# A change to a kernel

A Trainium2 kernel in Tile for eight cores. Each change is traced through the code before it is run; then its result is given, and at the end why.

## The inputs

From the reference program:

~~~python
D_MODEL = 1024
BATCH = 1
SEQ = 256
DEPTH = 2
GRID_W = 64
CTX_LEN = 256
EPS = 1e-6
ROPE_THETA = 10000.0
Q_BLOCK = 128
N_MOD = 6
CHUNK = 128
A_GROUPS = 4
A_WIDTH = 512
A_HEAD = A_WIDTH // A_GROUPS
B_WIDTH = 512
POOL_WINDOWS = (2, 4, 8, 16)
B_GROUP = B_WIDTH // len(POOL_WINDOWS)
AB_IN = 2 * A_WIDTH + B_WIDTH
AB_OUT = A_WIDTH + B_WIDTH
HEAD_DIM = 64
C_HEADS = 8
C_KV_HEADS = 2
C_Q = C_HEADS * HEAD_DIM
C_KV = C_KV_HEADS * HEAD_DIM
D_HEADS = 8
D_NOPE = 64
D_ROPE = 32
D_V = 64
Q_RANK = 384
KV_RANK = 256
OFF_KC = C_Q
OFF_VC = OFF_KC + C_KV
OFF_CQ = OFF_VC + C_KV
OFF_CKV = OFF_CQ + Q_RANK
OFF_KR = OFF_CKV + KV_RANK
CD_IN = OFF_KR + D_ROPE
CD_OUT = C_HEADS * HEAD_DIM + D_HEADS * D_V
D_FF = 2816
N_EXPERTS = 8
TOP_K = 2
D_FF_EXPERT = 2816
kernel_name = "hybrid_diffusion_prefix_trunk"
_drawn_inputs = setup_float32
def setup_float32(seed: int = 0) -> dict:
    key = jax.random.key(0)
    ks = iter(jax.random.split(key, 32))
    n_even = (DEPTH + 1) // 2
    n_odd = DEPTH // 2
    D = D_MODEL
    def nrm(shape, scale):
        return scale * jax.random.normal(next(ks), shape, jnp.float32)
    def gain(shape):
        return 1.0 + 0.1 * jax.random.normal(next(ks), shape, jnp.float32)
    return {
        "x": nrm((BATCH, SEQ, D), 1.0),
        "c": nrm((BATCH, D), 1.0),
        "ctx": nrm((BATCH, CTX_LEN, D), 1.0),
        "c_ctx": nrm((D,), 1.0),
        "ada_w": nrm((DEPTH, D, N_MOD * D), D ** -0.5),
        "ada_b": nrm((DEPTH, N_MOD * D), 0.02),
        "ab_w_in": nrm((n_even, D, AB_IN), D ** -0.5),
        "a_v_gain": gain((n_even, A_WIDTH)),
        "a_w_s": nrm((n_even, A_GROUPS, CHUNK, CHUNK), CHUNK ** -0.5),
        "a_b_s": gain((n_even, A_GROUPS, CHUNK)),
        "b_w_pool": nrm((n_even, len(POOL_WINDOWS), B_GROUP, B_GROUP), B_GROUP ** -0.5),
        "b_scale": gain((n_even, B_WIDTH)),
        "ab_w_out": nrm((n_even, AB_OUT, D), AB_OUT ** -0.5),
        "ffn_w_gate": nrm((n_even, D, D_FF), D ** -0.5),
        "ffn_w_up": nrm((n_even, D, D_FF), D ** -0.5),
        "ffn_w_down": nrm((n_even, D_FF, D), D_FF ** -0.5),
        "cd_w_in": nrm((n_odd, D, CD_IN), D ** -0.5),
        "c_q_gain": gain((n_odd, HEAD_DIM)),
        "c_k_gain": gain((n_odd, HEAD_DIM)),
        "d_cq_gain": gain((n_odd, Q_RANK)),
        "d_ckv_gain": gain((n_odd, KV_RANK)),
        "d_w_uq": nrm((n_odd, Q_RANK, D_HEADS * (D_NOPE + D_ROPE)), Q_RANK ** -0.5),
        "d_w_ukv": nrm((n_odd, KV_RANK, D_HEADS * (D_NOPE + D_V)), KV_RANK ** -0.5),
        "cd_w_out": nrm((n_odd, CD_OUT, D), CD_OUT ** -0.5),
        "moe_router": nrm((n_odd, D, N_EXPERTS), D ** -0.5),
        "moe_w_gate": nrm((n_odd, N_EXPERTS, D, D_FF_EXPERT), D ** -0.5),
        "moe_w_up": nrm((n_odd, N_EXPERTS, D, D_FF_EXPERT), D ** -0.5),
        "moe_w_down": nrm((n_odd, N_EXPERTS, D_FF_EXPERT, D), D_FF_EXPERT ** -0.5),
        "final_gain": gain((D,)),
    }
def setup_float32(seed=0):
    import zlib
    import numpy as np
    out = dict(_drawn_inputs(seed))
    spreads = {}
    factors = {'c_q_gain': 8.0, 'c_k_gain': 7.016, 'd_cq_gain': 3.794}
    for name, (base, spread) in spreads.items():
        noise = np.random.default_rng([zlib.crc32(name.encode()), seed]).standard_normal(out[name].shape)
        drawn = base * np.exp(spread * noise) if base else spread * noise
        out[name] = __import__('jax').numpy.asarray(drawn.astype(out[name].dtype))
    for name, factor in factors.items():
        out[name] = (out[name] * factor).astype(out[name].dtype)
    return out
def setup_inputs():
    return {k: jnp.asarray(v).astype(jnp.bfloat16) for k, v in setup_float32(0).items()}
~~~

## The kernel

This version passes the check below. Parts that the changes do not touch are left out, as marked.

~~~python
import numpy as np
import concourse.bass as bass
from concourse import mybir
BF = mybir.dt.bfloat16
F32 = mybir.dt.float32
H = mybir.dt.float16
I32 = mybir.dt.int32
ACT = mybir.ActivationFunctionType
OP = mybir.AluOpType
AX = mybir.AxisListType
G = [list(range(8))]
A8 = ("core_a", "core_b", "hbm")
EPS = 1e-6
NE = 8
FS = 352
MT = [(0, 128), (128, 128), (256, 96)]
MX = [0, 128, 224]
def input_shard_spec():
    return {
        "ada_w": (None, None, A8),
        "ada_b": (None, A8),
        "a_w_s": (None, None, ("core_b", "hbm"), None),
# ... lines 23 to 27 left out
        "moe_w_up": (None, None, None, A8),
        "moe_w_down": (None, None, A8, None),
    }
def _pool_table():
    t = np.zeros((8, 96, 4, 64), np.float32)
    for r in range(8):
        s = min(max(32 * r - 8, 0), 208)
        for g, w in enumerate((2, 4, 8, 16)):
            for i in range(32):
# ... lines 37 to 42 left out
                for v in range(2):
                    t[r, 48 * v + pos - s, g, 32 * v + i] -= 1.0
    return t
def _rope(rot):
    ax = rot // 2
    t = np.arange(256)
    inv = 10000.0 ** (-np.arange(0, ax, 2, dtype=np.float32) / ax)
    ang = np.concatenate([(t // 64)[:, None] * inv, (t % 64)[:, None] * inv], -1).astype(np.float32)
    return np.cos(ang), np.sin(ang)
def _rope_table():
    out = np.zeros((8, 64, 192), np.float32)
    cc, sc = _rope(64)
    cd, sd = _rope(32)
    for r in range(8):
        sl = slice(32 * r, 32 * r + 32)
        out[r, :32, 0:64] = np.concatenate([cc[sl], cc[sl]], 1)
        out[r, :32, 64:128] = np.concatenate([-sc[sl], sc[sl]], 1)
# ... lines 60 to 62 left out
        out[r, 32:, 128:160] = 1.0
    return out
def kernel(tc, ins, outs):
    nc = tc.nc
    V, S, T, P = nc.vector, nc.scalar, nc.tensor, nc.gpsimd
# ... lines 68 to 72 left out
    def sbpool(name, **kw):
        p = tc.sbuf_pool(name=name, bufs=1, **kw)
        es.append(p)
        return p.__enter__()
    wp = sbpool("wts")
    pers = sbpool("pers")
    cur = [pers]
    def phase(name):
        if cur[0] is not pers:
            es.pop().__exit__(None, None, None)
        cur[0] = sbpool(name, reuse_waits="tile") if name else pers
    psp = tc.psum_pool(name="ps", bufs=8)
    pp = psp.__enter__()
    def bank(dt=F32):
        return pp.tile([128, 512 if dt == F32 else 1024], dt, name="bank", tag="bank")
    PERS = set("cm zero iota1 iotaf eps dum xc s16a s16b vrow rtb gqk rtr ident triu onesD ones1 ct cth sil silf vec mine0 mine1 mt0 mt1 mods0 mods1 "
               "sc1_0 sc2_0 sc1_1 sc2_1 xT tmp sq hN rb h2 h1 rtf hb hm lg top nv0 ex".split())
    nrs = [0]
    def table(f, src=None):
        return S.activation(dum[:], eps[0:1, 0:1] if src is None else src, f, bias=eps[0:1, 0:1], scale=0.0)
    def rsq(dst, src, after=None):
        nrs[0] += 1
        t = at(list(dst.shape), F32, f"rsq{nrs[0]}")
        i = S.activation(t[:], src, ACT.Sqrt, bias=eps[0:dst.shape[0], 0:1])
        if after is not None:
            tc.add_manual_dep(i.ins, after.ins.name, NOSYNC, reason="table order")
        V.reciprocal(dst, t[:])
    def wt(shape, off, name, dt=BF):
        return wp.tile(shape, dt, name=name, tag=name, offset=off)
    def at(shape, dt, name, **kw):
        return (pers if name in PERS else cur[0]).tile(shape, dt, name=name, tag=name, **kw)
# ... lines 104 to 111 left out
    NOSYNC = mybir.DependencyInfo(mybir.DependencyClass.NoSync, mybir.DependencyReason.DATA)
    SYNC = mybir.DependencyInfo(mybir.DependencyClass.Sync, mybir.DependencyReason.DATA)
    gate = [None]
    depth = [2]
    def ldw(out, in_):
        i = ld(out=out, in_=in_)
        if gate[0] is not None:
            tc.add_manual_dep(i.ins, gate[0].ins.name, SYNC, reason="bulk load behind the exchange")
        if len(bulk) >= depth[0]:
            tc.add_manual_dep(i.ins, bulk[-depth[0]].ins.name, SYNC, reason="bulk load depth")
        bulk.append(i)
    def lds(out, in_):
        i = ld(out=out, in_=in_)
        tc.add_manual_dep(i.ins, bulk[-1].ins.name, NOSYNC, reason="small load behind the bulk load")
    xd, cd_ = ins["x"], ins["ctx"]
    vrow = at([96, 128], BF, "vrow")
    def lds2(out, in_):
        lds(out, in_)
    la = nc.scalar.dma_start
    GU = 11328
    DN = 6144
    w_ada0 = wt([128, 8, 768], 40960, "w_ada0")
    w_in = [wt([128, 8, 512], 8192 * i, f"w_in{i}") for i in range(3)]
    w_out = wt([128, 8, 1024], 24576, "w_out")
    w_fg = wt([128, 8, FS], 5 * GU, "w_fg")
    w_fu = wt([128, 8, FS], 5 * GU + 5632, "w_fu")
    w_fd = wt([128, 3, 1024], 6 * GU, "w_fd")
    w_ada1 = wt([128, 8, 768], 6 * GU + DN, "w_ada1")
# ... lines 140 to 143 left out
    def kp(src):
        return src.rearrange("(k p) n -> p k n", p=128)
    ada = ins["ada_w"]
    cm = at([128, 256], H, "cm")
# ... lines 148 to 150 left out
    def rows(p):
        return nc.s_assert_within(32 * p - 8 + 8 * ((7 - p) // 7) - 8 * (p // 7), 0, 208), nc.s_assert_within(128 * (p // 4), 0, 128)
    def own(p):
        return nc.s_assert_within(8 - 8 * ((7 - p) // 7) + 8 * (p // 7), 0, 16)
    def vload(a, b, src, q=nc.sync.dma_start):
        q(out=vrow[a:b, :], in_=src.rearrange("(k p) -> k p", p=128))
# ... lines 157 to 161 left out
    ld(out=cm[:], in_=c_mat[:])
    ldw(out=w_ada0[:, 0:4, :], in_=kp(ada[0, 0:512, :]))
    gpid = nc.gpsimd.partition_id()
    chunks = ((ld, pid, xd, tx), (nc.gpsimd.dma_start, gpid, cd_, tcx))
    for q, p, src, tt in chunks:
        q(out=tt[:], in_=src[0, bass.ds(rows(p)[1], 128), :])
    ldw(out=w_ada0[:, 4:8, :], in_=kp(ada[0, 512:1024, :]))
    for v, (q, p, src, tt) in enumerate(chunks):
        q(out=th[48 * v:48 * v + 48, :], in_=src[0, bass.ds(rows(p)[0], 48), :])
    win = ins["ab_w_in"]
    def ld_in(i):
        for h in range(2):
            ldw(out=w_in[i][:, 4 * h:4 * h + 4, :], in_=kp(win[0, 512 * h:512 * h + 512, 512 * i:512 * i + 512]))
    w_gu = [wt([128, 16 * FS], e * GU, f"w_gu{e}") for e in range(NE)]
    w_dn = [wt([128, 3, 1024], 8 * GU + e * DN, f"w_dn{e}") for e in range(NE)]
    def ld_down(dst, src):
        ldw(out=dst[:, 0:2, :], in_=src[0:256, :].rearrange("(m p) n -> p m n", p=128))
        ldw(out=dst[0:96, 2, :], in_=src[256:352, :])
    def ld_gu(es_, parts=(0, 1)):
        for e in es_:
            for a in parts:
                nm = ("moe_w_gate", "moe_w_up")[a]
                ldw(out=w_gu[e][:, 8 * FS * a:8 * FS * a + 8 * FS].rearrange("p (k n) -> p k n", k=8), in_=kp(ins[nm][0, e]))
    ld_in(1)
    idh = cm[:, 0:128]
# ... lines 187 to 219 left out
    def warm(n, after, bk_=None):
        ps = bank() if bk_ is None else bk_
        for i in range(n):
            m_ = T.matmul(ps[:], zero[:], iotaf[:], start=True, stop=True)
            tc.add_manual_dep(m_.ins, after.ins.name, SYNC, reason="clock keep-alive")
    mis = []
    def ada_mods(l, w):
# ... lines 227 to 236 left out
        mi = V.tensor_add(m[:], pv[:, :, 0:2], t[:])
        mis.append(mi)
        every = at([128, 8, 12], F32, f"mods{l}")
        gather(every[:], m[:].rearrange("p i v -> p (i v)"), "R p f -> S p R f", src=mi)
        M = every[:].rearrange("p r (i v) -> p (r i) v", v=2)
# ... lines 242 to 244 left out
        V.tensor_scalar_add(sc2[:], M[:, 32:40, :], 1.0)
        return dict(sh1=M[:, 0:8, :], sc1=sc1, g1=M[:, 16:24, :], sh2=M[:, 24:32, :], sc2=sc2, g2=M[:, 40:48, :])
    def xchg(out, in_, src=None, **kw):
        with tc.collective(replica_groups=G, shared_outs=[out], sems=1) as cc:
            (recv,) = cc.sems
            inc = cc.remote_dma_broadcast_einops(out, in_, remote_sem=recv, **kw)
            gate[0] = src or cc.last_trigger
            cc.wait_inc(recv, inc, acquire=[out])
    def xchg2(outs_, ins_, src=None, **kw):
        with tc.collective(replica_groups=G, shared_outs=[o[:] for o in outs_], sems=2) as cc:
            incs = [cc.remote_dma_broadcast_einops(o[:], i, remote_sem=r, **kw) for o, i, r in zip(outs_, ins_, cc.sems)]
            gate[0] = src or cc.last_trigger
            for o, r, n in zip(outs_, cc.sems, incs):
                cc.wait_inc(r, n, acquire=[o[:]])
    def gather(out, in_, pat, src=None, **kw):
        xchg(out, in_, src, repeat=pat, **kw)
    def a2a(out, in_, src=None, pat="R p S f -> S p R f"):
        xchg(out, in_, src, rearrange=pat)
# ... lines 263 to 266 left out
    def msq(i):
        t, n = tiles[i]
        return S.activation(junk[0:n, :], t[0:n, :], ACT.Square, scale=1.0 / 32, accum_out=ms[0:n, i:i + 1])
    msq(0)
    msq(1)
# ... lines 272 to 280 left out
    pt = at([96, 4, 64], H, "pt")
    lds(pt[:], c_pool[bass.ds(pid, 1), :, :, :].rearrange("a p g t -> (a p) g t"))
    bsb = at([128, 4, 32], BF, "bsb")
    lds(bsb[:], ins["a_b_s"][0:1].flatten().partition_broadcast(128).rearrange("a (g p) -> a g p", g=4))
# ... lines 285 to 287 left out
    for h in range(2):
        ldw(out=w_out[:, 4 * h:4 * h + 4, :], in_=kp(wo[0, 512 * h:512 * h + 512, :]))
    ldw(out=w_fg[:], in_=kp(ins["ffn_w_gate"][0]))
    ldw(out=w_fu[:], in_=kp(ins["ffn_w_up"][0]))
    ld_down(w_fd, ins["ffn_w_down"][0])
    V.tensor_copy(triu[:], cm[:, 128:256])
    hCH = [at([128, 8, 128], H, "hC0"), at([128, 8, 128], H, "hC1"), at([128, 8, 96], H, "hH")]
    def token_t(i):
# ... lines 296 to 298 left out
        tc.add_manual_dep(ti.ins, mis[0].ins.name, NOSYNC, reason="modulation vectors first")
# ... lines 300 to 303 left out
        if i:
            S.copy(out=hCH[i][:], in_=pv[:, :, 0:n])
        else:
            V.tensor_copy(hCH[i][:], pv[:, :, 0:n])
    token_t(0)
# ... lines 309 to 318 left out
    V.tensor_copy(xT[:].rearrange("p k (v t) -> p k v t", v=2),
                  pv[:, :, 0:96].rearrange("p k (v t) -> p k v t", v=2)[:, :, :, bass.ds(own(nc.vector.partition_id()), 32)])
    hH = hCH[2][:].rearrange("p k (v t) -> p k v t", v=2)
    def mod1(ap, k, v, eng):
        sc, sh = m0["sc1"][:, k, v:v + 1], m0["sh1"][:, k, v:v + 1]
        if eng == 2:
            P.tensor_scalar(ap, ap, sc, sh, OP.mult, OP.add)
        elif eng:
            S.activation(ap, ap, ACT.Identity, bias=sh, scale=sc)
        else:
            V.tensor_scalar(ap, ap, sc, sh, OP.mult, OP.add)
    for v in range(2):
# ... lines 331 to 346 left out
    for g in range(4):
        for k in range(8):
            T.matmul(pu[:, g, :], w_in[0][:, k, 128 * g:128 * g + 128], hH[:, k, :, bass.ds(oT_, 32)], start=(k == 0), stop=(k == 7), skip_group_check=True)
    ug = at([128, 4, 64], F32, "ug")
    ugi = S.activation(ug[:], pu, ACT.Gelu)
# ... lines 352 to 364 left out
    zb = at([96, 512], H, "zb")
    S.copy(out=zb[:], in_=psz[0:96, :])
    cat = at([128, 8, 64], H, "cat")
    psp_ = bank()
# ... lines 369 to 371 left out
    pool_t = at([128, 4, 64], H, "pool_t")
    S.copy(out=pool_t[:], in_=ppv)
    wsv = at([128, 2, 4, 32], H, "wsv")
    for v in range(2):
# ... lines 376 to 391 left out
    def vb(a):
        return a.unsqueeze(3).to_broadcast([128, 8, 2, 32])
    def v4(a):
        return a.rearrange("p k (v t) -> p k v t", v=2)
    last = [None]
    sq = at([128, 8, 64], BF, "sq")
# ... lines 398 to 400 left out
    def resid(pss_, g, n=64, sc=None, st=None, np_=4, out=None, sh=None, wm=(0, 0)):
        st = bank() if st is None else st
        w = 8 // np_
        def bc(a, q):
            if n == 64:
                return a[:, q, :].unsqueeze(3).to_broadcast([128, q.stop - q.start, 2, 32])
            return a[:, q, 0:1].to_broadcast([128, q.stop - q.start, 32])
        def v4(a, q):
            return a[:, q, 0:n].rearrange("p k (v t) -> p k v t", v=2) if n == 64 else a[:, q, 0:n]
        for h in range(0, 8, w):
            q = slice(h, h + w)
            pv = pss_[h // 4][:, 0:4 * n].rearrange("p (k t) -> p k t", k=4)
            z = slice(h % 4, h % 4 + w)
            V.tensor_mul(v4(tmp, q), v4(pv, z), bc(g, q))
            last[0] = V.tensor_add(xT[:, q, 0:n], xT[:, q, 0:n], tmp[:, q, 0:n])
            si = S.activation(sq[:, q, 0:n], xT[:, q, 0:n], ACT.Square)
            for k in range(h, h + w):
                T.matmul(st[:, 0:n], onesD[:], sq[:, k, 0:n], start=(k == 0), stop=(k == 7))
            if wm[h // 4] and h % 4 == 4 - w:
                warm(wm[h // 4], si)
        V.tensor_mul(v4(xc, slice(0, 8)), v4(xT, slice(0, 8)), bc(sc, slice(0, 8)))
        rsq(rb[:, 0:n], st[:, 0:n])
        for h in (0, 4):
            q = slice(h, h + 4)
            last[0] = V.tensor_mul(hN[:, q, 0:n], xc[:, q, 0:n], rb[:, 0:n].unsqueeze(1).to_broadcast([128, 4, n]))
            if sh is not None:
                last[0] = V.tensor_add(v4(hN if out is None else out, q), v4(hN, q), bc(sh, q))
    pm2 = [bank(), bank()]
    for b_ in pm2:
# ... lines 430 to 435 left out
    resid(pm2, m0["g1"], 64, m0["sc2"], out=h2, sh=m0["sh2"], wm=(0, 9))
    table(ACT.Silu, rb[0:1, 0:1])
    warm(4, last[0])
    phase("ph_ffn")
    H2 = [at([128, 8, 256], H, f"H2{h}") for h in range(2)]
    xchg2(H2, [h2[:, 4 * h:4 * h + 4, :].rearrange("p k t -> p (k t)") for h in range(2)], src=last[0], repeat="R p f -> S p R f")
    ldw(out=w_ada1[:], in_=kp(ada[1]))
    for h in range(2):
        ldw(out=w_cd[:, 4 * h:4 * h + 4, :], in_=kp(ins["cd_w_in"][0, 512 * h:512 * h + 512, :]))
    ldw(out=w_uq[:], in_=kp(ins["d_w_uq"][0]))
    ldw(out=w_ukv[:], in_=kp(ins["d_w_ukv"][0]))
    vload(64, 72, ins["final_gain"][:], lds2)
    vload(72, 75, ins["d_cq_gain"][0, :], lds2)
    vload(75, 77, ins["d_ckv_gain"][0, :], lds2)
    rtb = at([64, 192], F32, "rtb")
    lds(rtb[:], c_rope[bass.ds(pid, 1), :, :].rearrange("a p t -> (a p) t"))
    gqk = at([64, 4, 64], BF, "gqk")
    for i, nm in enumerate(("c_q_gain", "c_k_gain")):
# ... lines 454 to 462 left out
    for m, (o, n) in enumerate(MT):
        pg, pu_ = bank(), bank()
        for w, ps in ((w_fg, pg), (w_fu, pu_)):
            for k in range(8):
                T.matmul(ps[0:n, :], w[:, k, o:o + n], H2v[k // 4][:, :, k % 4, :], start=(k == 0), stop=(k == 7))
        S.activation(sg[0:n, :], pg[0:n, :], ACT.Silu)
        V.tensor_mul(fact[0:n, m, :], sg[0:n, :], pu_[0:n, :])
    table(ACT.Sqrt, fact[0:1, 2, 0:1])
# ... lines 471 to 474 left out
    for hf in range(2):
        for j in range(4 * hf, 4 * hf + 4):
# ... lines 477 to 480 left out
            if j % 2:
                pi = S.copy(out=part[hf][:, :, j % 4, :], in_=src)
            else:
                V.tensor_copy(part[hf][:, :, j % 4, :], src)
    xchg2(fr, [p[:].rearrange("p s j t -> p s (j t)") for p in part], src=pi, rearrange="R p S f -> S p R f")
    co = ins["cd_w_out"][0]
    ldw(out=w_co[0:64, :, :], in_=co[0:512, :].rearrange("(r p) n -> p r n", p=64))
    ldw(out=w_co[64:128, :, :], in_=co[512:1024, :].rearrange("(r p) n -> p r n", p=64))
    ld_gu(range(0, 2))
    for hf in range(2):
        ps = bank()
        for r in range(8):
            T.matmul(ps[:, 0:256], idh, fr[hf][:, r, :], start=(r == 0), stop=(r == 7))
        psf.append(ps)
        if hf == 0:
            warm(3, pi)
# ... lines 497 to 509 left out
    tc.add_manual_dep(ci.ins, last[0].ins.name, NOSYNC, reason="late load")
    zp = []
    for a, b in ((1152, 1440), (768, 1152), (512, 768), (0, 512)):
        ps = bank()
        for k in range(8 if a else 4):
            T.matmul(ps[0:64, 0:b - a], h1[:, k, :], w_cd[:, k, a:b], start=(k == 0), stop=(k == 7))
        zp.append(ps)
    zA, zB, zC, zD = [z[0:64, :] for z in zp]
    pk = at([64, 8, 448], H, "pk")
# ... lines 519 to 527 left out
    S.activation(cn[:, 384:640], zA[:, 0:256], ACT.Copy, scale=st1[:, 11:12])
    S.copy(out=krs[:], in_=zA[:, 256:288])
    zn = at([64, 10, 64], H, "zn")
    sqr = at([64, 10, 64], H, "sqr")
    qi = [None]
    def qk_norm(z, a, b):
        qi[0] = S.activation(sqz[:, a:b, :], z, ACT.Square, scale=0.125)
        V.tensor_reduce(st1[:, a:b], sqz[:, a:b], AX.X, OP.add)
        rsq(st1[:, a:b], st1[:, a:b])
        V.tensor_mul(zn[:, a:b], z, st1[:, a:b].unsqueeze(2).to_broadcast([64, b - a, 64]))
        V.tensor_mul(sqr[:, a:b, 0:32], zn[:, a:b, 32:64], tabs[:, 1, a:b, 0:32])
        V.tensor_mul(sqr[:, a:b, 32:64], zn[:, a:b, 0:32], tabs[:, 1, a:b, 32:64])
        V.tensor_mul(zn[:, a:b], zn[:, a:b], tabs[:, 0, a:b])
# ... lines 541 to 552 left out
    for a in range(2):
        ps = bank()
        for k in range(3):
            T.matmul(ps[0:64, 0:384], cnT[:, k, :], w_uq[:, k, 384 * a:384 * a + 384], start=(k == 0), stop=(k == 2))
        qd.append(ps[0:64, 0:384].rearrange("p (h d) -> p h d", d=96))
    kvp = []
    for a in range(2):
        ps = bank()
        for k in range(2):
            T.matmul(ps[0:64, :], cnT[:, 3 + k, :], w_ukv[:, k, 512 * a:512 * a + 512], start=(k == 0), stop=(k == 1))
        kvp.append(ps[0:64, :].rearrange("p (h d) -> p h d", h=4))
    krr = at([64, 2, 32], F32, "krr")
    P.tensor_mul(krr[:, 0, 0:16], krs[:, 16:32], rtb[:, 160:176])
# ... lines 566 to 569 left out
    ai = V.tensor_add(pk[:, :, 0:64], zn[:, 0:8], sqr[:, 0:8])
    ci = S.copy(out=pk[:, :, 128:192].rearrange("p (a b) d -> p a b d", a=2),
           in_=zC[:, 128:256].rearrange("p (a d) -> p a d", a=2).unsqueeze(2).to_broadcast([64, 2, 4, 64]))
    tc.add_manual_dep(ci.ins, qi[0].ins.name, NOSYNC, reason="norms first")
    qr = at([64, 8, 2, 32], F32, "qr")
    qs = at([64, 8, 32], F32, "qs")
    def rt(a, b):
        return rtb[:, a:b].unsqueeze(1).to_broadcast([64, 8, b - a])
    for a in range(2):
        q4 = slice(4 * a, 4 * a + 4)
        S.copy(out=qs[:, q4], in_=qd[a][:, :, 64:96])
        S.copy(out=pk[:, q4, 192:256], in_=qd[a][:, :, 0:64])
    P.tensor_mul(qr[:, :, 0, 0:16], qs[:, :, 16:32], rt(160, 176))
    P.tensor_mul(qr[:, :, 0, 16:32], qs[:, :, 0:16], rt(176, 192))
    P.tensor_mul(qr[:, :, 1, :], qs[:], rt(128, 160))
    ri_ = V.tensor_add(pk[:, :, 256:288], qr[:, :, 0, :], qr[:, :, 1, :])
    tc.add_manual_dep(ri_.ins, ai.ins.name, NOSYNC, reason="last on the path")
    for a in range(2):
        q4 = slice(4 * a, 4 * a + 4)
        S.copy(out=pk[:, q4, 384:448], in_=kvp[a][:, :, 64:128])
        pi = S.copy(out=pk[:, q4, 288:352], in_=kvp[a][:, :, 0:64])
    rk = at([64, 8, 448], H, "rk")
    ti = table(ACT.Exp, pk[0:1, 7, 288:289])
    a2a(rk[:], pk[:], src=ri_)
    warm(8, pi)
    ld_gu([2, 3])
    ld_gu([4], [0])
    v2 = at([128, 4, 128], H, "v2")
    for i, vo in enumerate((128, 384)):
        for b in range(2):
            P.tensor_copy(v2[64 * b:64 * b + 64, :, 64 * i:64 * i + 64], rk[:].rearrange("p (c b) f -> p c b f", b=2)[:, :, b, vo:vo + 64])
    pq = bank(H)
    for r in range(8):
        T.transpose(pq[:, 64 * r:64 * r + 64], rk[:, r, 0:128], idh[0:64, 0:64])
    qT = [at([64, 256], H, "qT0"), at([96, 256], H, "qT1")]
    kT = [at([64, 512], H, "kT0"), at([96, 512], H, "kT1")]
    V.tensor_copy(qT[0][:].rearrange("p (r t) -> p r t", r=8), pq[0:64, 0:512].rearrange("p (r t) -> p r t", r=8)[:, :, 0:32])
    S.copy(out=kT[0][:], in_=pq[64:128, 0:512])
    pq, pk_ = bank(H), bank(H)
    for r in range(8):
        T.transpose(pq[0:96, 32 * r:32 * r + 32], rk[0:32, r, 192:288], idh[0:32, 0:32])
    for r in range(8):
        T.transpose(pk_[0:96, 64 * r:64 * r + 64], rk[:, r, 288:384], idh[0:64, 0:64])
    V.tensor_copy(qT[1][:], pq[0:96, 0:256])
    S.copy(out=kT[1][:], in_=pk_[0:96, 0:512])
    oT = at([128, 8, 32], H, "oT")
    mx = at([128, 4], F32, "mx")
    sm = at([128, 4], F32, "sm")
    pr = [at([128, 512], H, f"pr{c}") for c in range(4)]
    prT = [at([128, 4, 128], H, f"prT{c}") for c in range(4)]
    scs = []
    prev = [None]
    def score(c):
        i, b = c // 2, c % 2
        sc = (64, 96)[i] ** -0.5
        ps = bank()
        T.matmul(ps[:], qT[i][:, 128 * b:128 * b + 128], kT[i][:], start=True, stop=True)
        scs.append(ps)
        r_ = V.tensor_reduce(mx[:, c:c + 1], ps[:], AX.X, OP.max)
        if prev[0] is not None:
            tc.add_manual_dep(r_.ins, prev[0].ins.name, NOSYNC, reason="softmax order")
        m_ = prev[0] = V.tensor_scalar_mul(mx[:, c:c + 1], mx[:, c:c + 1], -sc)
        e_ = S.activation(pr[c][:], ps[:], ACT.Exp, bias=mx[:, c:c + 1], scale=sc, accum_out=sm[:, c:c + 1])
        return e_, m_
    e0, m1_ = score(0)
    e1, _ = score(1)
    score(2)
    score(3)
    pso = bank()
    for c in range(4):
        i, b = c // 2, c % 2
        V.reciprocal(sm[:, c:c + 1], sm[:, c:c + 1])
        V.tensor_scalar_mul(pr[c][:], pr[c][:], sm[:, c:c + 1])
        pt_ = bank(H)
        for r in range(4):
            T.transpose(pt_[:, 128 * r:128 * r + 128], pr[c][:, 128 * r:128 * r + 128], idh)
        if b:
            S.copy(out=prT[c][:].rearrange("p r q -> p (r q)"), in_=pt_[:, 0:512])
        else:
            V.tensor_copy(prT[c][:].rearrange("p r q -> p (r q)"), pt_[:, 0:512])
        for r in range(4):
            T.matmul(pso[64 * i:64 * i + 64, 128 * b:128 * b + 128], v2[:, r, 64 * i:64 * i + 64], prT[c][:, r, :], start=(r == 0), stop=(r == 3), skip_group_check=True)
        if b:
            oi = V.tensor_copy(oT[64 * i:64 * i + 64].rearrange("p r t -> p (r t)"), pso[64 * i:64 * i + 64, 0:256])
    ro = at([128, 8, 32], H, "ro")
    table(ACT.Sqrt, prT[3][0:1, 0, 0:1])
    a2a(ro[:], oT[:], src=oi)
    ld_gu([4], [1])
    ld_gu([5])
    pm2 = [bank(), bank()]
    for j in range(8):
        for r in range(8):
            T.matmul(pm2[j // 4][:, 32 * (j % 4):32 * (j % 4) + 32], w_co[:, r, 128 * j:128 * j + 128], ro[:, r, :], start=(r == 0), stop=(r == 7), skip_group_check=True)
    resid(pm2, m1["g1"], 32, m1["sc2"], sh=m1["sh2"])
    table(ACT.Exp, rb[0:1, 0:1])
    psl = bank()
    for k in range(8):
        T.matmul(psl[0:32, 0:8], hN[:, k, 0:32], rtf[:, k, :], start=(k == 0), stop=(k == 7))
    hb = at([128, 8, 32], H, "hb")
    S.copy(out=hb[:], in_=hN[:, :, 0:32])
    pst = bank(H)
    for k in range(8):
        T.transpose(pst[0:32, 128 * k:128 * k + 128], hb[:, k, :], idh)
    hm = at([32, 1032], H, "hm")
    S.copy(out=hm[:, 0:512], in_=pst[0:32, 0:512])
    S.copy(out=hm[:, 512:1024], in_=pst[0:32, 512:1024])
    lg = at([32, 8], F32, "lg")
    V.tensor_copy(lg[:], psl[0:32, 0:8])
    top = at([32, 8], F32, "top")
    V.max(top[:], lg[:])
    nv0 = at([32, 2], F32, "nv0")
    V.tensor_scalar_mul(nv0[:, 0:1], top[:, 0:1], -1.0)
    ex = at([32, 8], F32, "ex")
    S.activation(ex[:], lg[:], ACT.Exp, bias=nv0[:, 0:1])
    V.scalar_tensor_tensor(lg[:], lg[:], top[:, 1:2], ex[:], OP.is_ge, OP.mult)
    V.tensor_reduce(nv0[:, 1:2], lg[:], AX.X, OP.add)
    V.reciprocal(nv0[:, 1:2], nv0[:, 1:2])
    hi = V.tensor_scalar_mul(hm[:, 1024:1032], lg[:], nv0[:, 1:2])
    table(ACT.Silu, hm[0:1, 1024:1025])
    phase("ph_moe")
    hall = at([128, 2, 1032], H, "hall")
    gather(hall[:], hm[:], "R (p b) f -> S (R p) b f", sizes={"b": 2}, src=hi)
    depth[0] = 4
    def ld_dn(e):
        src = ins["moe_w_down"][0, e]
        ldw(out=w_dn[e][:, 0:2, :], in_=src[0:256, :].rearrange("(m p) n -> p m n", p=128))
        ldw(out=w_dn[e][:, 2, :], in_=src[224:352, :])
    for e in range(2):
        ld_dn(e)
    ld_gu([6])
    for e in range(2, 4):
        ld_dn(e)
    ld_gu([7])
    for e in range(4, 8):
        ld_dn(e)
    psp.__exit__(None, None, None)
    with tc.psum_pool(name="mps", bufs=1) as mp:
        pp = [mp.tile([128, 4, 256], F32, name=f"pp{i}", tag=f"pp{i}") for i in range(3)]
        gb = [mp.tile([128, 512], F32, name=f"gb{i}", tag=f"gb{i}") for i in range(2)]
        two = [p[:].rearrange("p a n -> p (a n)")[:, 512 * h:512 * h + 512] for p in pp for h in range(2)]
        bk = two[0:4] + [g[:] for g in gb] + two[4:6]
        ET = mybir.EngineType
        ri = at([1, 24], I32, "ri")
        sizes = (1, 256, 4, 2, 1024)
        for z, v in enumerate(sizes):
            V.memset(ri[0:1, 16 + z:17 + z], v)
        why = "the counts are clamped to 1..256 and the starts to 256..768 just before the load"
        def vals(eng, a, b, lo, hi):
            return nc.values_load_multi_w_load_instructions(ri[0:1, a:b], engines=[eng], min_val=lo, max_val=hi,
                                                            skip_runtime_bounds_check_because=why)[1]
        const = {}
        for nm, et in (("pe", ET.PE), ("act", ET.Activation), ("dve", ET.DVE)):
            z = 1 if nm == "pe" else 5
            const[nm] = dict(zip(sizes, vals(et, 16, 16 + z, 1, 1024)))
        sgm = [at([128, 256], F32, f"sgm{i}") for i in range(2)]
        for i in range(2):
            P.memset(sgm[i][:], 0.0)
        for i in (4, 5):
            T.matmul(bk[i], zero[:], iotaf[:], start=True, stop=True)
        mk = at([128, 2, 8], BF, "mk")
        V.tensor_scalar(mk[:], hall[:, :, 1024:1032], 0.0, None, OP.is_gt)
        rkp = bk[0][:, 0:24].rearrange("p (a e) -> p a e", a=3)
        T.matmul(rkp[:, 2, :], ones1[:], mk[:, 0, :], start=True, stop=False, skip_group_check=True)
        T.matmul(rkp[:, 2, :], ones1[:], mk[:, 1, :], start=False, stop=True, skip_group_check=True)
        T.matmul(rkp[:, 0, :], triu[:], mk[:, 0, :], start=True, stop=True, skip_group_check=True)
        T.matmul(rkp[:, 1, :], ones1[:], mk[:, 0, :], start=True, stop=False, skip_group_check=True)
        T.matmul(rkp[:, 1, :], triu[:], mk[:, 1, :], start=False, stop=True, skip_group_check=True)
        V.tensor_scalar(ri[:, 0:8], rkp[0:1, 2, :], 1.0, 256.0, OP.max, OP.min)
        r1 = at([128, 2, 8], F32, "r1")
        V.scalar_tensor_tensor(r1[:], rkp[:, 0:2, :], 1.0, mk[:], OP.add, OP.mult)
        cnt = at([128, 8], F32, "cnt")
        cnti = V.tensor_copy(cnt[:], rkp[:, 2, :])
        smt = at([128, 4, 256], H, "smt")
        yc = [at([128, 4, 1024], H, f"yc{i}") for i in range(2)]
        sub = tc.sbuf_pool(name="sub1", bufs=1, reuse_waits="tile")
        cur[0] = sub.__enter__()
        pe_t = [at([128, 2, 256], BF, f"pe{e}") for e in range(4)]
        mul = [None]
        yc0 = [None]
        def onehot(e):
            for b in range(2):
                i = V.tensor_scalar(pe_t[e % 4][:, b, :], iota1[:], r1[:, b, e:e + 1], None, OP.is_equal)
                if mul[0] is not None:
                    tc.add_manual_dep(i.ins, mul[0].ins.name, NOSYNC, reason="after the product")
        onehot(0)
        gt = at([128, 2, 8], F32, "gt")
        mkf = at([128, 2, 8], F32, "mkf")
        cum = at([128, 9], F32, "cum")
        V.memset(cum[:, 0:1], 0.0)
        one8 = at([128, 8], F32, "one8")
        V.memset(one8[:], 1.0)
        V.tensor_tensor_scan(cum[:, 1:9], one8[:], cnt[:], 0.0, OP.mult, OP.add)
        V.tensor_scalar(ri[:, 8:16], cum[0:1, 0:8], 512.0, 256.0, OP.min, OP.add)
        onehot(1)
        regs = {}
        cnts = {}
        def shapes(nm, en, base, pats):
            eng, c = {"pe": T, "act": S, "dve": V}[en], const[en]
            full = [[(c.get(a, a) if isinstance(a, int) else a, c.get(b, b) if isinstance(b, int) else b) for a, b in p + [(1, 1)] * (4 - len(p))]
                    for p in pats]
            for q in range(0, 8, 4):
                eng.move_shape([eng.shape_register(base + q + z) for z in range(4)], full[q:q + 4])
            regs[nm] = [eng.shape_register(base + q) for q in range(8)]
        for nm, et in (("pe", ET.PE), ("act", ET.Activation), ("dve", ET.DVE)):
            cnts[nm] = vals(et, 0, 8, 1, 256)
        shapes("pe", "pe", 0, [[(1, v)] for v in cnts["pe"]])
        shapes("act", "act", 0, [[(1, v), (256, 4)] for v in cnts["act"]])
        shapes("act1", "act", 8, [[(1, v)] for v in cnts["act"]])
        def later_shapes():
            for nm, et, base in (("dve", ET.DVE, 0), ("act", ET.Activation, 16)):
                offs = vals(et, 8, 16, 256, 768)
                shapes(nm + "_in", nm, base, [[(1, v), (256, 4), (0, 2)] for v in cnts[nm]])
                shapes(nm + "_out", nm, base + 8, [[(1, v), (1024, 4), (o, 2)] for v, o in zip(cnts[nm], offs)])
        hg = [at([128, 8, 256], BF, f"hg{i}") for i in range(2)]
        fa = [at([128, 3, 256], BF, f"fa{i}") for i in range(3)]
        def gather_mm(e, g, pb=None):
            pb = pp[0] if pb is None else pb
            for a in range(4):
                k = 4 * g + a
                for b in range(2):
                    T.matmul(pb[:, a, :].shape_from_register(regs["pe"][e]), hall[:, b, 128 * k:128 * k + 128],
                             pe_t[e % 4][:, b, :].shape_from_register(regs["pe"][e]), start=(b == 0), stop=(b == 1), skip_group_check=True)
            dst = hg[e % 2][:, 4 * g:4 * g + 4, :]
            S.activation(dst.shape_from_register(regs["act"][e]), pb[:].shape_from_register(regs["act"][e]), ACT.Copy)
        ng = [0]
        def gu_mm(e, m):
            o = MX[m]
            pb = gb[ng[0] % 2][:].rearrange("p (a n) -> p a n", a=2)
            ng[0] += 1
            for a in range(2):
                for k in range(8):
                    T.matmul(pb[:, a, :].shape_from_register(regs["pe"][e]), w_gu[e][:, (8 * a + k) * FS + o:(8 * a + k) * FS + o + 128],
                             hg[e % 2][:, k, :].shape_from_register(regs["pe"][e]), start=(k == 0), stop=(k == 7), skip_group_check=True)
            s_ = sgm[m % 2]
            S.activation(s_[:].shape_from_register(regs["act1"][e]), pb[:, 0, :].shape_from_register(regs["act1"][e]), ACT.Silu)
            mul[0] = V.tensor_mul(fa[e % 3][:, m, :], s_[:], pb[:, 1, :])
            if m == 1 and yc0[0] is not None:
                tc.add_manual_dep(mul[0].ins, yc0[0].ins.name, NOSYNC, reason="bank first")
            if m == 2:
                V.memset(fa[e % 3][0:32, 2, :], 0.0)
        def spread(pb):
            return pb[:].unsqueeze(1).to_broadcast([128, 4, 4, 256])
        def down_mm(e, g, pb=None):
            pb = pp[1 + g] if pb is None else pb
            for a in range(4):
                j = 4 * g + a
                for m in range(3):
                    T.matmul(pb[:, a, :].shape_from_register(regs["pe"][e]), w_dn[e][:, m, 128 * j:128 * j + 128],
                             fa[e % 3][:, m, :].shape_from_register(regs["pe"][e]), start=(m == 0), stop=(m == 2), skip_group_check=True)
            if g:
                S.activation(yc[g][:].shape_from_register(regs["act_out"][e]), spread(pb).shape_from_register(regs["act_in"][e]), ACT.Copy)
            else:
                yc0[0] = V.tensor_scalar(yc[g][:].shape_from_register(regs["dve_out"][e]), spread(pb).shape_from_register(regs["dve_in"][e]), 1.0, None,
                                         OP.mult)
        cp = at([128, 2, 8], F32, "cp")
        chi = at([128, 2, 4], F32, "chi")
        scm = at([128, 2, 512], H, "scm")
        scl = at([128, 512], H, "scl")
        gather_mm(0, 0)
        gather_mm(0, 1, pp[1])
        later_shapes()
        P.tensor_copy(gt[:], hall[:, :, 1024:1032])
        P.tensor_copy(mkf[:], mk[:])
        P.tensor_tensor(cp[:], r1[:], cum[:, 0:8].unsqueeze(1).to_broadcast([128, 2, 8]), OP.add)
        P.tensor_mul(cp[:], cp[:], mkf[:])
        def scatter_matrix(e):
            def after(i):
                tc.add_manual_dep(i.ins, mul[0].ins.name, NOSYNC, reason="after the product")
            if e == 1:
                after(V.tensor_reduce(chi[:, :, 0:1], cp[:], AX.X, OP.max))
                after(V.tensor_reduce(chi[:, :, 1:2], cp[:], AX.X, OP.add))
                after(V.tensor_reduce(chi[:, :, 3:4], gt[:], AX.X, OP.add))
                P.tensor_sub(chi[:, :, 1:2], chi[:, :, 1:2], chi[:, :, 0:1])
                after(V.tensor_tensor(cp[:], cp[:], chi[:, :, 0:1].to_broadcast([128, 2, 8]), OP.is_equal))
                P.tensor_mul(cp[:], cp[:], gt[:])
            if e == 2:
                after(V.tensor_reduce(chi[:, :, 2:3], cp[:], AX.X, OP.add))
                P.tensor_sub(chi[:, :, 3:4], chi[:, :, 3:4], chi[:, :, 2:3])
            b = (e - 2) % 2
            if e in (2, 3):
                P.tensor_scalar(scm[:, b, :], iotaf[:], chi[:, b, 0:1], chi[:, b, 2:3], OP.is_equal, OP.mult)
            if e in (4, 5):
                P.tensor_scalar(scl[:], iotaf[:], chi[:, b, 1:2], chi[:, b, 3:4], OP.is_equal, OP.mult)
                P.tensor_add(scm[:, b, :], scm[:, b, :], scl[:])
        for e in range(NE):
            more = e + 1 < NE
            gu_mm(e, 2)
            if e + 2 < NE:
                onehot(e + 2)
            if e == NE - 1:
                b7 = bk[0].bitcast(H).rearrange("p (s t) -> p s t", s=4)
                for s in range(4):
                    for b in range(2):
                        T.transpose(b7[:, s, 128 * b:128 * b + 128], scm[:, b, 128 * s:128 * s + 128], idh)
                S.copy(out=smt[:, 0:2], in_=b7[:, 0:2])
                V.tensor_copy(smt[:, 2:4], b7[:, 2:4])
            if e >= 1:
                scatter_matrix(e)
            if more:
                gather_mm(e + 1, 0)
            gu_mm(e, 0)
            if e:
                down_mm(e - 1, 0)
            if more:
                gather_mm(e + 1, 1)
            gu_mm(e, 1)
            if e:
                down_mm(e - 1, 1)
        ys = [wt([128, 4, 512], 2 * GU + 4096 * h, f"ys{h}", H) for h in range(2)]
        part2 = [wt([128, 8, 4, 32], 2 * GU + 8192 + 2048 * h, f"part2{h}", H) for h in range(2)]
        yr = [wt([128, 8, 128], 4 * GU + 2048 * h, f"yr{h}", H) for h in range(2)]
        def slots(hf, s, bi):
            pb = bk[bi].bitcast(H)[:, 512 * (s % 2):512 * (s % 2) + 512]
            for j in range(4):
                T.transpose(pb[:, 128 * j:128 * j + 128], yc[hf][:, j, 256 + 128 * s:256 + 128 * s + 128], idh)
            if s % 2:
                S.copy(out=ys[hf][:, s, :], in_=pb)
            else:
                V.tensor_copy(ys[hf][:, s, :], pb)
        def scat(hf, j):
            return bk[((4, 5), (3, 1))[hf][j // 2]][:, 256 * (j % 2):256 * (j % 2) + 256]
        def scatter(hf):
            for j in range(4):
                for s in range(4):
                    T.matmul(scat(hf, j), ys[hf][:, s, 128 * j:128 * j + 128], smt[:, s, :], start=(s == 0), stop=(s == 3), skip_group_check=True)
        def pack(hf):
            for j in range(4):
                src = scat(hf, j).rearrange("p (b s t) -> p s t b", b=2, s=8)
                dst = part2[hf][:, :, j, :].rearrange("p s (t b) -> p s t b", b=2)
                if j % 2:
                    S.copy(out=dst, in_=src)
                else:
                    i = V.tensor_copy(dst, src)
            return i
        for hf, bi in enumerate((3, 1)):
            slots(hf, 0, bi)
            slots(hf, 1, bi)
        down_mm(NE - 1, 0, pp[2])
        down_mm(NE - 1, 1, pp[1])
        for hf, bi in enumerate((6, 0)):
            slots(hf, 2, bi)
            slots(hf, 3, bi)
            scatter(hf)
            pi = pack(hf)
        xchg2(yr, [p[:].rearrange("p s j t -> p s (j t)") for p in part2], rearrange="R p S f -> S p R f")
        warm(4, pi, bk[7])
        for hf in range(2):
            for r in range(8):
                T.matmul(bk[(2, 6)[hf]][:, 0:128], idh, yr[hf][:, r, :], start=(r == 0), stop=(r == 7))
        table(ACT.Sqrt, part2[1][0:1, 0, 3, 0:1])
# ... lines 920 to 922 left out
        for hf in range(2):
            pb = bk[3 + hf]
            S.copy(out=hb[:, 4 * hf:4 * hf + 4, :], in_=hN[:, 4 * hf:4 * hf + 4, 0:32])
            pb = pb.bitcast(H)
            for k in range(4):
                T.transpose(pb[0:32, 128 * k:128 * k + 128], hb[:, 4 * hf + k, :], idh)
            if hf:
                V.tensor_copy(hmo[hf][:], pb[0:32, 0:512])
            else:
                S.copy(out=hmo[hf][:], in_=pb[0:32, 0:512])
        xchg2(oall, [h[:] for h in hmo], repeat="R p f -> S p R f")
        for hf, q in enumerate((nc.sync, nc.scalar)):
# ... lines 935 to 939 left out
~~~

## The check

Each version is built for the chip and then run in the instruction-level simulator with its race detector on. The run must end, and the outputs must be finite and agree with the reference within bounds. A version can fail by a data race, a semaphore race, a deadlock, NaN or inf, wrong values, a read of memory that it has not written, or a refusal by the build. The simulator fills memory that was never written with NaN and refuses most reads of bytes that still belong to an earlier tile. Tile gives a tile its slot at its first write; tiles of one tag take their slots in the order in which the code first writes them, while other ready work may be reordered; a deadlock over slots is found when the kernel is built.

## Change 1, to the kernel above

~~~diff
--- before.py
+++ after.py
@@ -687,15 +687,16 @@
     hi = V.tensor_scalar_mul(hm[:, 1024:1032], lg[:], nv0[:, 1:2])
     table(ACT.Silu, hm[0:1, 1024:1025])
     phase("ph_moe")
+    def ld_dn(e):
+        src = ins["moe_w_down"][0, e]
+        P.memset(w_dn[e][0:32, 2, :].bitcast(F32), 0.0)
+        ldw(out=w_dn[e][:, 0:2, :], in_=src[0:256, :].rearrange("(m p) n -> p m n", p=128))
+        ldw(out=w_dn[e][32:128, 2, :], in_=src[256:352, :])
+    ld_dn(0)
     hall = at([128, 2, 1032], H, "hall")
     gather(hall[:], hm[:], "R (p b) f -> S (R p) b f", sizes={"b": 2}, src=hi)
     depth[0] = 4
-    def ld_dn(e):
-        src = ins["moe_w_down"][0, e]
-        ldw(out=w_dn[e][:, 0:2, :], in_=src[0:256, :].rearrange("(m p) n -> p m n", p=128))
-        ldw(out=w_dn[e][:, 2, :], in_=src[224:352, :])
-    for e in range(2):
-        ld_dn(e)
+    ld_dn(1)
     ld_gu([6])
     for e in range(2, 4):
         ld_dn(e)
@@ -724,7 +725,7 @@
         sgm = [at([128, 256], F32, f"sgm{i}") for i in range(2)]
         for i in range(2):
             P.memset(sgm[i][:], 0.0)
-        for i in (4, 5):
+        for i in range(2, 8):
             T.matmul(bk[i], zero[:], iotaf[:], start=True, stop=True)
         mk = at([128, 2, 8], BF, "mk")
         V.tensor_scalar(mk[:], hall[:, :, 1024:1032], 0.0, None, OP.is_gt)
@@ -762,6 +763,7 @@
         V.tensor_scalar(ri[:, 8:16], cum[0:1, 0:8], 512.0, 256.0, OP.min, OP.add)
         onehot(1)
         regs = {}
+        lastoff = []
         cnts = {}
         def shapes(nm, en, base, pats):
             eng, c = {"pe": T, "act": S, "dve": V}[en], const[en]
@@ -778,6 +780,7 @@
         def later_shapes():
             for nm, et, base in (("dve", ET.DVE, 0), ("act", ET.Activation, 16)):
                 offs = vals(et, 8, 16, 256, 768)
+                lastoff.append(offs[-1])
                 shapes(nm + "_in", nm, base, [[(1, v), (256, 4), (0, 2)] for v in cnts[nm]])
                 shapes(nm + "_out", nm, base + 8, [[(1, v), (1024, 4), (o, 2)] for v, o in zip(cnts[nm], offs)])
         hg = [at([128, 8, 256], BF, f"hg{i}") for i in range(2)]
@@ -793,20 +796,18 @@
             S.activation(dst.shape_from_register(regs["act"][e]), pb[:].shape_from_register(regs["act"][e]), ACT.Copy)
         ng = [0]
         def gu_mm(e, m):
-            o = MX[m]
+            o, w = MX[m], 128
             pb = gb[ng[0] % 2][:].rearrange("p (a n) -> p a n", a=2)
             ng[0] += 1
             for a in range(2):
                 for k in range(8):
-                    T.matmul(pb[:, a, :].shape_from_register(regs["pe"][e]), w_gu[e][:, (8 * a + k) * FS + o:(8 * a + k) * FS + o + 128],
+                    T.matmul(pb[0:w, a, :].shape_from_register(regs["pe"][e]), w_gu[e][:, (8 * a + k) * FS + o:(8 * a + k) * FS + o + w],
                              hg[e % 2][:, k, :].shape_from_register(regs["pe"][e]), start=(k == 0), stop=(k == 7), skip_group_check=True)
             s_ = sgm[m % 2]
-            S.activation(s_[:].shape_from_register(regs["act1"][e]), pb[:, 0, :].shape_from_register(regs["act1"][e]), ACT.Silu)
-            mul[0] = V.tensor_mul(fa[e % 3][:, m, :], s_[:], pb[:, 1, :])
+            S.activation(s_[0:w, :].shape_from_register(regs["act1"][e]), pb[0:w, 0, :].shape_from_register(regs["act1"][e]), ACT.Silu)
+            mul[0] = V.tensor_mul(fa[e % 3][0:w, m, :], s_[0:w, :], pb[0:w, 1, :])
             if m == 1 and yc0[0] is not None:
                 tc.add_manual_dep(mul[0].ins, yc0[0].ins.name, NOSYNC, reason="bank first")
-            if m == 2:
-                V.memset(fa[e % 3][0:32, 2, :], 0.0)
         def spread(pb):
             return pb[:].unsqueeze(1).to_broadcast([128, 4, 4, 256])
         def down_mm(e, g, pb=None):
@@ -816,6 +817,14 @@
                 for m in range(3):
                     T.matmul(pb[:, a, :].shape_from_register(regs["pe"][e]), w_dn[e][:, m, 128 * j:128 * j + 128],
                              fa[e % 3][:, m, :].shape_from_register(regs["pe"][e]), start=(m == 0), stop=(m == 2), skip_group_check=True)
+                if e == NE - 1 and a % 2:
+                    z = slice(a - 1, a + 1)
+                    if a == 1:
+                        V.tensor_copy(yc[g][:, z, bass.ds(lastoff[0], 256)], pb[:, z, :])
+                    else:
+                        S.copy(out=yc[g][:, z, bass.ds(lastoff[1], 256)], in_=pb[:, z, :])
+            if e == NE - 1:
+                return
             if g:
                 S.activation(yc[g][:].shape_from_register(regs["act_out"][e]), spread(pb).shape_from_register(regs["act_in"][e]), ACT.Copy)
             else:
~~~

### Trace

1. Hunks in order.
 - `ld_dn` moves above the `hall` gather. It gains `P.memset(w_dn[e][0:32, 2, :].bitcast(F32), 0.0)`, and its last load becomes 96 rows into partitions 32..127. `ld_dn(0)` runs before the gather.
 - The zeroing matmuls go from `bk[4..5]` to `bk[2..7]`.
 - `lastoff` keeps `offs[-1]`, DVE first and then Activation.
 - `gu_mm` gains `w = 128` slices and loses the memset of `fa[...][0:32, 2, :]`.
 - For `e == NE - 1`, `down_mm` copies pairs of `a` with a full 256 columns to `yc[g][:, z, bass.ds(lastoff[.], 256)]` and returns early.

2. Do the third down tile's rows still match? `MX[2] = 224`, so `gu_mm(e, 2)` puts columns 224..351 on partitions 0..127, and partitions 32..127 are columns 256..351. The load places `src[256:352]` there: 96 rows on 96 partitions. Partitions 0..31 of `fa[:, 2]` now hold columns 224..255 a second time, and they meet zero weights. Rows 224..255 are already counted through m=1 (128..255). The sum is right as long as `fa` is finite there.

3. Is `fa[0:32, 2]` finite? `V.tensor_mul(fa[e % 3][0:w, m, :], s_[0:w, :], pb[0:w, 1, :])` writes all 128 partitions and 256 columns. `sgm` was set by `P.memset(sgm[i][:], 0.0)`, and the `gb` banks are still zeroed because range(2, 8) contains 4 and 5. The removed memset wrote after the multiply. The down matmul now waits for the multiply alone, which is its true producer.

4. Memset legality: the BF slice [32, 1024] bitcast gives F32 [32, 512], in SBUF, starting at partition 0. Byte offset within the tile is 2·1024·2 = 4096, a multiple of 4. GpSimd may write SBUF. The memset (partitions 0..31, m=2) and the two loads (m 0..1; partitions 32..127 of m=2) cover every byte that `w_dn[e][:, m, ...]` reads.

5. Does the early `ld_dn(0)` trample older weights or wait in a circle? `w_dn[0]` sits at 8·11328 = 90624 and ends at 96768. It lies above `w_ada1`, which ends at 74112 + 12288 = 86400; the offsets of `w_cd` and `w_co` are in left-out lines. Whatever occupied those bytes, the last printed reader is no later than the `w_co` matmul group before `resid`, which precedes `hi`. The loads carry `gate[0]` = `oi`, earlier than those `w_co` reads, so the gate alone would not protect `w_co` if it lay there. The tile's release dependency, which covers all accessors, does. The memset on Pool may stand ahead of the gather's Pool work, yet what it waits for is earlier PE work that needs nothing from this gather. No cycle arises. Depth is still 2 for these loads, and they chain onto `bulk[-2]`, both finished without the gather.

6. Memsets for e=1..7 stand after the gather and before `P.memset(sgm...)`. Their regions reach 90624 + 49152 = 139776, disjoint from every `w_gu` (ending at 90560). The older occupants are read only before `hi`, so Pool does not wait on the MoE loop.

7. Zeroing matmuls: `bk` is [pp0 low, pp0 high, pp1 low, pp1 high, gb0, gb1, pp2 low, pp2 high]. Indices 2..7 cover pp1, both gb and pp2, each a 512-column F32 write filling one bank. `rkp` uses `bk[0]`, untouched. PSUM total is 3·2 + 2 = 8 banks. These first writes need the old `ps` banks released; their last readers, such as the copies from `pst` and `psl`, come before `hi`.

8. Which columns does the new copy read? For g=0, `pb` is pp[2]; for g=1, pp[1]. The matmuls write only `cnt` columns; columns from cnt to 255 are older contents.
 - pp[2]: zeros or outputs of earlier experts, finite.
 - pp[1] low: zeros, the `gather_mm(0, 1, pp[1])` result, or earlier outputs.
 - pp[1] high is `bk[3]`: `slots(0, 0, 3)` and `slots(0, 1, 3)` filled it with fp16 transposes, halves 0..511 and 512..1023.
 Thus every byte is written. The PSUM page of the Trainium skill states that `start` clears bits and not data, so reading stale columns returns data.

9. Can those fp16 pairs, read as F32, be NaN or inf? The high half supplies sign and exponent. An F32 exponent of 255 needs an fp16 exponent of 31, hence an fp16 inf or NaN. Finite values give finite words. The cast to fp16 overflows only when the word exceeds 65504, i.e. an fp16 value of about 7.5 or more (0x4780 and up); 3.9 gives under 512. The stored values are one rank's sum over 352 of 2816 hidden units with weights of scale 2816^-0.5, order 0.4 in size, so 7.5 is remote.

10. Where do the surplus columns land? Two experts per token over 256 tokens give 512 slots, so `cum[:, 7] = 512 - cnt7` and o7 = 768 - cnt7. With cnt7 = 60: o7 = 708, valid data 708..767, surplus 768..963. With cnt7 = 0: 768..1023. With cnt7 = 256: 512..767. `slots` reads 256 + 128·s for s 0..3, i.e. 256..767. The surplus is never read, and the maximum end 768 + 256 = 1024 stays inside `yc`.

11. Order against early `slots` 0 and 1: these read yc 256..511 before `down_mm(NE - 1, ...)`. The new write starts at o7 ≥ 512, so no needed value is missed. Expert 6 ends at o7, or leaves one clamped junk column there when empty; the later e=7 copy covers it, or it is at 768. Copies and later `slots(hf, 2)` and `slots(hf, 3)` touch the same tile, where the tile tracker orders them.

12. Engine match of the offsets: `later_shapes` loops DVE and then Activation, so `lastoff[0]` is a DVE value used in `V.tensor_copy` and `lastoff[1]` an Activation value used in `S.copy`. Both are appended before the loop of experts. Bounds 256..768 are declared in `vals`. One extra value per engine stays live.

13. Bank use inside the split copies: at a=1 the reader takes `pb[:, 0:2, :]`, one bank of 2048 bytes, while PE goes on to a=2 in the next bank. At a=3 ScalarE reads the second bank. Four features are covered: a 0,1 on V and 2,3 on S, for both g. The early return skips only the spread copy and the update of `yc0[0]`, which no later `gu_mm` consults. Later reuse of `bk[6]` by `slots` and of `bk[3]` by `scat` follows these reads under bank tracking. Output offset may be odd; fp16 needs only 2-byte alignment in SBUF.

14. Weighing: no certain fault was found. The riskiest new access is the full-width read of pp[1]'s high bank for the last expert over fp16 leftovers. It closes by the finite-word argument and by `256 + 128 * s` ending at 767. What remains is builder handling of the dynamic destination and the long-lived offset. The forecast is that the version passes.

Verdict before the run: it passes the check (chance of passing: 84 in 100).

### Result

The version passed the check.

## Why change 1 passed

A near version read memory that it had not written, or went out of bounds:

~~~text
concourse.bass_interp.WorkerFailure: Worker process crashed during simulation: 1 (exit code 1), 2 (exit code 1), 3 (exit code 1), 4 (exit code 1), 5 (exit code 1), 6 (exit code 1), 7 (exit code 1), 8 (exit code 1)
Worker 1 raised RuntimeError: Attempt to read data for psum tensor pp2_1526 (id: 73) accessed memory that's potentially conflicting with
- bank_977 (line 87, id: 32)
- bank_1306 (line 87, id: 63)
- bank_1458 (line 87, 
~~~

From that version to this one:

~~~diff
--- before.py
+++ after.py
@@ -726,5 +726,5 @@
         for i in range(2):
             P.memset(sgm[i][:], 0.0)
-        for i in (4, 5):
+        for i in range(2, 8):
             T.matmul(bk[i], zero[:], iotaf[:], start=True, stop=True)
         mk = at([128, 2, 8], BF, "mk")
~~~

The riskiest access is the full-width read for the last expert, `pb[:, z, :]` in `down_mm`. It takes 256 columns per feature, while the matmuls write only the count held in `regs["pe"][e]`. Before the change, the evacuation read through `spread(pb)` with a count-shaped pattern, so the columns past the largest count were never read.

Expert 7 reads pp[2] for g=0 and pp[1] for g=1. `for i in range(2, 8)` with a 512-column `zero` by `iotaf` matmul gives both halves of pp[1] and pp[2] their own writes first.

The near version zeroed only `bk[4]` and `bk[5]`, the two `gb` banks. In pp[2], `down_mm(e, 1)` for e = 0..6 had written only count-wide columns, so the rest still belonged to the old `bank` tiles. The message says exactly that: a read of `pp2_1526` conflicting with `bank_977`, `bank_1306` and `bank_1458`. The reader is likely the `V.tensor_copy` at a = 1, g = 0. pp[1]'s low bank had the same exposure (not run). Its high bank is already filled by `slots(0, 0, 3)` and `slots(0, 1, 3)`.

The surplus does no harm. It starts at 768, and `slots` reads `yc` only up to 767. The rule on earlier tiles' bytes comes from the check and the message.

On a chip. No chip run of this version is shown, and a pass in the simulator leaves that open.

The trace in hindsight. The forecast was right. Steps 7 and 8 decided it: indices 2..7 cover pp[1] and pp[2], and the columns the matmuls skip hold zeros or earlier results. Step 14 misplaces the risk in "The riskiest new access is the full-width read of pp[1]'s high bank": that bank is fully written by the `slots` transposes even without the new zeroing, and the near run failed on pp2. The bounds in steps 10 and 11 recount correctly (708 + 255 = 963, 768 + 255 = 1023). Step 5 rested on left-out lines for the older occupants under `w_dn[0]`, and step 9 on an estimated size of 0.4. The pass settles, for the simulator, the early `ld_dn(0)` and the dynamic destination that step 14 left open.

To carry over. When a count-shaped PSUM read is widened to a fixed width, check that every column of every bank it may read was written under its own tile, because matmuls with a count-shaped output leave the rest to the earlier tiles of that memory.
